# A change to a kernel

A Trainium2 kernel in raw Bass. Each change is traced through the code before it is run; then its result is given, and at the end why.

## The inputs

From the reference program:

~~~python
D_MODEL = 1024
BATCH = 1
SEQ = 512
DEPTH = 2
GRID_W = 64
CTX_LEN = 256
N_MIXERS = 2
N_FNET_LAYERS = (DEPTH + 1) // 2
N_RWKV_LAYERS = DEPTH // 2
N_VRES_LAYERS = N_RWKV_LAYERS - 1
FNET_GROUPS = 4
FNET_GROUP_DIM = D_MODEL // FNET_GROUPS
HEAD_SIZE = 64
N_HEADS = D_MODEL // HEAD_SIZE
D_DECAY_LORA = 64
D_AAA_LORA = 64
D_MV_LORA = 32
D_GATE_LORA = 128
N_DIRS = 2
N_EXPERTS = 16
D_EXPERT = 1024
CAPACITY_FACTOR = 2
NORM_EPS = 1e-6
LNX_EPS = 64e-5
HEAD_DIM = 64
N_GROUP_HEADS = 4
GROUP_WIDTH = N_GROUP_HEADS * HEAD_DIM
MIX_WIDTH = 4 * GROUP_WIDTH
MLA_Q_RANK = 256
MLA_KV_RANK = 128
MLA_NOPE = 64
MLA_ROPE = 32
MLA_V = 64
SWA_KV_HEADS = 2
SWA_WINDOW = 128
IDX_HEADS = 8
IDX_DIM = 32
DSA_TOPK = 256
FOX_HEADS = 4
D_FF = 4 * D_MODEL
ROPE_THETA = 10000.0
Q_BLOCK = 128
EPS = 1e-6
IN_WIDTH = sum(IN_SPLITS)
_drawn_inputs = setup_inputs
def setup_inputs(seed=0):
    out = dict(first_inputs(seed))
    for name, value in second_inputs(seed + 1).items():
        if name != "x":
            out[name + "_2"] = value
    return out
def setup_inputs(seed=0):
    import zlib
    import numpy as np
    out = dict(_drawn_inputs(seed))
    spreads = {}
    factors = {'ada_b': 3.033,
     'fnet_bo': 7.535,
     'rw_w1': 3.38,
     'rw_w2': 3.361,
     'rw_lnx_b': 8.0,
     'mla_q_norm_2': 8.0,
     'mla_kv_norm_2': 5.794,
     'swa_sinks_2': 8.0,
     'fox_b_f_2': 3.88}
    for name, (base, spread) in spreads.items():
        noise = np.random.default_rng([zlib.crc32(name.encode()), seed]).standard_normal(out[name].shape)
        drawn = base * np.exp(spread * noise) if base else spread * noise
        out[name] = __import__('jax').numpy.asarray(drawn.astype(out[name].dtype))
    for name, factor in factors.items():
        out[name] = (out[name] * factor).astype(out[name].dtype)
    return out
~~~

## The kernel

This version passes the check below. Parts that the changes do not touch are left out, as marked.

~~~python
import concourse.bass as bass
from concourse import mybir
from contextlib import ExitStack, contextmanager
import math
import numpy as np
D = 1024
KT = D // 128
NX, NC = 512, 256
NE = 16
CAPX, CAPC = 2 * NX // NE, 2 * NC // NE
FILL = CAPX + CAPC
HALF = 512
RING = 3
ADA_SLABS, FNET_SLABS, EXPERT_SLABS, RWKV_SLABS, LAYER_SLABS = 24, 3, 6, 9, 24
SLABS = ADA_SLABS + FNET_SLABS + 2 * NE * EXPERT_SLABS + RWKV_SLABS + 2 * LAYER_SLABS
WORK = 24 * 1024 + 256 + NX
# ... lines 17 to 32 left out
for _name, _w in [("ident", 128), ("ones", 128), ("headones", 128), ("iota_row", CAPX + CAPC), ("iota_col", 2),
# ... lines 34 to 45 left out
FN = {}
_n = 0
for _name, _w in [("C", 2 * 129), ("S", 2 * 128), ("cx", 2 * 257), ("cc", 129), ("sx", 2 * 255), ("sc", 127), ("alt", 386), ("w128", 1024)]:
    FN[_name] = (_n, _n + _w)
    _n += _w
# ... lines 51 to 57 stand in the diff
RK_PE, RK_DVE, RK_ACT, RK_POOL = [], [], [], []
for _d in range(2):
    _a = 1 - _d
    _z = [("z", _a, _j) for _j in range(1, 12)]
    RK_PE += [("x0", _d, _b) for _b in range(3)]
# ... lines 63 to 98 left out
for _name in RK_PE:
# ... lines 100 to 103 left out
    elif _k in ("x0", "XX", "ar", "bc", "y"):
        RK_READ[_name] = {_xx % 2: [("dve", _name)]}
        _xx += 1
    elif _k in ("mv", "T", "wu"):
        RK_READ[_name] = {2 + _t % 2: [("act", _name)]}
        _t += 1
    elif _k == "z":
# ... lines 111 to 126 left out
ATTENTION = [(_v, _i) for _v in VARIANTS for _i in range(NX // 128)]
# ... lines 128 to 157 left out
AT_BANK, AT_FREE = {}, {}
# ... lines 159 to 172 left out
class Steps:
    def __init__(self, order):
        self.order, self.last = order, 0
    def next(self, *name):
        at = place_in(self.order, name)
        n, self.last = at - self.last, at
        assert n > 0, name
        return n
    def one(self, *name):
        n = self.next(*name)
        assert n == 1, name
        return n
    def rest(self):
        n, self.last = len(self.order) - self.last, 0
        return n
class Tally:
    def __init__(self):
        self.n = 0
        self.loops = []
    def at(self, more=0):
        v = self.n + more
        for i, per in self.loops:
            v = i * per + v
        return v
EX_PE = {
    True: ["xs0", "xs1", "xsc", "putx", "putc", "g0", "u0", "g1", "T0", "u1", "T1", "d0", "d1",
           "sx0", "sx1", "sx2", "sx3", "sc0", "sx4", "sx5", "sx6", "sx7", "sc1"],
    False: ["xs0", "xs1", "putx", "g0", "u0", "g1", "T0", "u1", "T1", "d0", "d1"] + [f"sx{_f}" for _f in range(8)],
}
EX_DVE = {
    True: ["xs0", "xs1", "xsc", "putx", "putc", "hid0", "hid1", "ys0", "ys1",
           "sx0", "sx1", "sx2", "sx3", "sc0", "sx4", "sx5", "sx6", "sx7", "sc1"],
    False: ["xs0", "xs1", "putx", "hid0", "hid1", "ys0", "ys1"] + [f"sx{_f}" for _f in range(8)],
}
EX_ACT = ["g0", "g1", "T0", "T1"]
EX_BANK = {
    True: {
        "xs0": (0, "dve", "sx3", 1), "xs1": (1, "dve", "sc0", 1), "xsc": (2, "dve", "sc0", 1),
        "putx": (3, "dve", "sc1", 1), "putc": (4, "dve", "sx5", 1),
        "g0x": (5, "dve", "sx6", 1), "g0c": (6, "dve", "sx7", 1), "u0x": (7, "dve", "sc1", 1), "u0c": (0, "dve", "xs0", 0),
        "g1x": (1, "dve", "xs1", 0), "g1c": (2, "dve", "xsc", 0), "T0x": (3, "dve", "putx", 0), "T0c": (4, "dve", "putc", 0),
# ... lines 214 to 219 left out
    False: {
        "xs0": (0, "dve", "ys0", 1), "xs1": (1, "act", "T1", 1), "putx": (2, "dve", "ys1", 1),
        "g0x": (3, "dve", "sx5", 1), "u0x": (4, "dve", "sx6", 1), "g1x": (5, "dve", "sx7", 1), "T0x": (6, "dve", "sx3", 1),
        "u1x": (7, "dve", "sx4", 1), "d0x": (0, "dve", "xs0", 0), "T1x": (1, "dve", "xs1", 0), "d1x": (2, "dve", "putx", 0),
        "sx0": (3, "act", "g0", 0), "sx1": (4, "dve", "hid0", 0), "sx2": (5, "act", "g1", 0), "sx3": (6, "act", "T0", 0),
        "sx4": (7, "dve", "hid1", 0), "sx5": (3, "dve", "sx0", 0), "sx6": (4, "dve", "sx1", 0), "sx7": (5, "dve", "sx2", 0),
    },
}
def place_in(order, name):
    return order.index(name) + 1
# ... lines 230 to 237 stand in the diff
    def next(self, name):
        self.t[name].n += 1
        return self.t[name].at()
    def first_bank(self):
        self.bank = 0
        return self.t["filled"].at()
    def reuses(self):
        return self.bank >= self.width
    def reused(self):
        return self.t["filled"].at(1 - self.width)
# ... lines 248 to 264 stand in the diff
        with self.eng.Fori(0, turns) as i:
            for k, t in self.t.items():
                t.loops.append((i, PER.get(name, {}).get(k, 0)))
            yield i
            for k, t in self.t.items():
                t.loops.pop()
                got = t.n - first[k]
                if got and got != PER.get(name, {}).get(k, 0):
                    self.K.wrong.add((name, k, got))
                if got:
                    t.n = first[k] + PER.get(name, {}).get(k, 0) * turns
def build(nc, slabs_d, vecs_d, tabs1_d, tabs2_d, aux_d, lora_d, x_d, ctx_d, out_d, kv_d):
# ... lines 277 to 281 left out
    with stack:
        def sb(name, shape):
            return stack.enter_context(nc.sbuf_tensor(name, shape, f32))
        def sem(name):
            return stack.enter_context(nc.semaphore(name))
        ring = [sb(f"ring{s}", [128, KT, HALF]) for s in range(RING)]
        resx, resc = sb("resx", [128, KT, NX]), sb("resc", [128, KT, NC])
        hx, hc = sb("hx", [128, KT, NX]), sb("hc", [128, KT, NC])
        vecs, tabs1 = sb("vecs_sb", [128, NVEC]), sb("tabs1_sb", [128, NTAB1])
        mod = sb("mod", [128, 2, 6, KT, 2])
        cell = sb("cell", [1, 1])[:, :]
# ... lines 293 to 299 stand in the diff
        ex_filled, ex_drained, ex_drained_act = (sem(n) for n in ("ex_filled", "ex_drained", "ex_drained_act"))
        norm_dve, norm_act, norm_pe, norm_pool = (sem(n) for n in ("norm_dve", "norm_act", "norm_pe", "norm_pool"))
        mix_filled, mix_drained = sem("mix_filled"), sem("mix_drained")
        slab_used, filled, drained, fed, mix_used = (sem(n) for n in ("slab_used", "filled", "drained", "fed", "mix_used"))
        asked, answered, tables_loaded, aux_loaded, stored = (sem(n) for n in ("asked", "answered", "tables_loaded", "aux_loaded", "stored"))
# ... lines 305 to 311 stand in the diff
            return tabs1[:, TAB1[name][0]:TAB1[name][1]]
        def cut(whole, at, *shape):
            n = math.prod(shape)
            v = whole[:, at:at + n]
            if len(shape) == 2:
                v = v.rearrange("p (a b) -> p a b", a=shape[0])
            if len(shape) == 3:
                v = v.rearrange("p (a b c) -> p a b c", a=shape[0], b=shape[1])
            return v
        def flat(t):
            return t[:, :, :].rearrange("p a b -> p (a b)")
# ... lines 323 to 337 left out
        gate_bias = cut(work, WORK - 2 * KT, KT, 2)
# ... lines 339 to 347 left out
        w128, o = cut(work, o, D), o + D
        assert o <= 16384
        ux, uc = cut(work, 16384, KT, NX), cut(work, 16384 + KT * NX, KT, NC)
        wsum = [cut(work, 16384 + 4096 * q, 8, HALF) for q in range(2)]
        o = 16384 + 8192
        nyq, o = cut(work, o, KT, 2), o + 2 * KT
        ghalf, o = cut(work, o, KT, 2), o + 2 * KT
        ngate, o = cut(work, o, KT, 2), o + 2 * KT
# ... lines 356 to 363 stand in the diff
        amax, o = cut(work, o, 6), o + 6
        affT, o = cut(work, o, 768), o + 768
        left, o = cut(work, o, 768), o + 768
# ... lines 367 to 388 stand in the diff
        HG, o = cut(work, o, NX), o + NX
        rw0 = o
        Kst, o = cut(work, o, KT, 768), o + KT * 768
        Vst, o = cut(work, o, KT, 768), o + KT * 768
        mixed3 = [[cut(work, o - KT * 768 + 768 * (2 * j + q), 768) for q in range(2)] for j in range(3)]
# ... lines 394 to 410 left out
        assert o <= WORK, o
# ... lines 412 to 431 left out
        assert o <= rw0 + 2 * KT * 768 + 3 * 768, o
        X, XT = XX[:, 0, :, :], XX[:, 1, :, :]
        lw65, Lx65, Rev65 = (z.rearrange("p (c n) -> p c n", c=NCH) for z in (lw, Lx, Rev))
        hxf, hcf, rcf = flat(hx), flat(hc), flat(resc)
        E0 = ADA_SLABS + FNET_SLABS + NE * EXPERT_SLABS
        ring_a, ring_b = (flat(ring[(E0 + q) % RING]) for q in (5, 6))
# ... lines 438 to 464 left out
        S, o = cut(work, o, HEADS, NX), o + HEADS * NX
        PT, o = cut(work, o, HEADS, NX), o + HEADS * NX
        spare, o = cut(work, o, NX), o + NX
        assert o <= WORK, o
        up = cut(work, o2, 32, NX)
# ... lines 470 to 478 left out
        assert o <= NTAB1, o
# ... lines 480 to 514 left out
        def ex_count(order, l, i, name, first=0):
            per = {c: len(order[c]) if isinstance(order, dict) else len(order) for c in (True, False)}
            names = order[l == 0] if isinstance(order, dict) else order
            return i * per[l == 0] + (first + (NE // 2 * per[True] if l else 0) + place_in(names, name))
# ... lines 519 to 541 left out
        @block.sync
        def _(sp):
            sp.dma_start(vecs[:, :], vecs_d).then_inc(tables_loaded, 16)
            sp.dma_start(tabs1[:, :], tabs1_d).then_inc(tables_loaded, 16)
            sp.dma_start(resx[:, :, :], x_d.rearrange("(k p) t -> p k t", p=128)).then_inc(tables_loaded, 16)
# ... lines 547 to 559 stand in the diff
                            engine, step = others[q]
                            if engine == "act":
                                sp.wait_ge(ex_drained_act, ex_act(l, i, step))
                            else:
                                sp.wait_ge(ex_drained, ex_dve(l, i, step))
# ... lines 565 to 572 stand in the diff
            r0 = e0 + NE * EXPERT_SLABS
            e1 = r0 + RWKV_SLABS
            l0 = e1 + NE * EXPERT_SLABS
            single(0, e0, 0)
            experts(0, e0, 0)
            single(r0, r0 + 3, 48)
            sp.wait_ge(kv_staged, 1)
            sp.dma_start(kv_d[0, 0:KT].rearrange("q p t -> p q t"), Kst).then_inc(kv_stored, 16)
            sp.dma_start(kv_d[0, KT], Kst[:, KT - 1, :]).then_inc(kv_stored, 16)
            single(r0 + 3, r0 + 5, 48)
            sp.wait_ge(kv_staged, 2)
            sp.dma_start(kv_d[1, 0:KT].rearrange("q p t -> p q t"), Vst).then_inc(kv_stored, 16)
            sp.dma_start(kv_d[1, KT], Vst[:, KT - 1, :]).then_inc(kv_stored, 16)
            sp.wait_ge(kv_stored, 64)
            def load_keys(p):
                sp.dma_start(ktile, kv_d[0, p]).then_inc(k_loaded, 16)
                sp.dma_start(wa2, lora_d[p, :, 0:256]).then_inc(k_loaded, 16)
            def load_values(p):
                sp.dma_start(vtile, kv_d[1, p]).then_inc(v_loaded, 16)
            def load_gate(p):
                sp.dma_start(g2p, lora_d[p, :, 256:384]).then_inc(g_loaded, 16)
# ... lines 594 to 596 left out
            with sp.Fori(0, KT) as p:
                sp.wait_ge(*rk_done("dve", p, "ksr"))
                load_keys(p + 1)
                sp.wait_ge(*rk_done("dve", p, "res"))
                load_gate(p)
                sp.wait_ge(*rk_done("dve", p, "bonus"))
                load_values(p + 1)
# ... lines 604 to 610 stand in the diff
        def _(pe):
            me = Side(pe, K)
            t = me.t
            def mm(out, lhsT, rhs, k, n):
                return pe.matmul(out, lhsT, rhs, start=(k == 0), stop=(k == n - 1))
            def square_sum(k, parts):
                pe.wait_ge(norm_act, me.next("na"))
# ... lines 618 to 621 left out
            def scaled(k):
                pe.wait_ge(norm_dve, me.t["nd"].at(k + 1 - KT))
            def shifted(k):
                pe.wait_ge(norm_act, me.t["na"].at(k + 1 - KT))
            def transposed(parts):
# ... lines 627 to 631 left out
                m.then_inc(filled, me.add("filled"))
            def dense(segs, first=None, then=None):
                pe.wait_ge(slab_loaded[me.slot()], me.landed())
                w = me.next_slab()
                for j in range(4):
                    for h, n in segs:
# ... lines 638 to 640 left out
                        for k in range(KT):
                            if first and j == 0:
                                first(k)
                            m = mm(b[:, 0:n], w[:, k, j * 128:(j + 1) * 128], h[:, k, :], k, KT)
                        m.then_inc(filled, me.add("filled"))
# ... lines 646 to 656 left out
            pe.wait_ge(answered, 1)
            pe.wait_ge(fed, me.next("fed"))
            def ada_slab(n):
                pe.wait_ge(slab_loaded[me.slot()], me.landed())
# ... lines 661 to 664 left out
                m.then_inc(filled, me.add("filled"))
                pe.drain().then_inc(slab_used, 1)
            for n in range(RING):
# ... lines 668 to 670 left out
            me.t["na"].n += 1 + KT
            me.t["nd"].n += KT
            with me.loop("ada", ADA_SLABS // RING - 1):
                for n in range(RING):
                    pe.wait_ge(drained, me.t["filled"].at(1 - RING))
                    ada_slab(n)
            pe.wait_ge(fed, me.next("fed"))
            pe.wait_ge(drained, me.first_bank())
            for n in range(0, ADA_SLABS, 4):
# ... lines 680 to 682 left out
                m.then_inc(filled, me.add("filled"))
            pe.wait_ge(drained, me.first_bank())
            pe.wait_ge(slab_loaded[me.slot()], me.landed())
# ... lines 686 to 690 left out
            for pair in range(2):
                for i, (src, at, n, part, _) in enumerate(FN_TILES):
# ... lines 693 to 696 left out
                    for q in range(2):
                        for k in range(2):
                            kt = 4 * pair + 2 * q + k
# ... lines 700 to 704 left out
                    m.then_inc(filled, me.add("filled"))
            pe.wait_ge(fed, me.next("fed"))
            pe.wait_ge(drained, me.first_bank())
            def even(b, of):
# ... lines 709 to 713 left out
                mm(b[0:n, 257:386], of(AE[:, 2, :]), fn("cc"), 1, 2).then_inc(filled, me.add("filled"))
            for g in range(4):
                for part in range(2):
# ... lines 717 to 721 left out
                    else:
                        mm(b[:, 0:255], AO[:, 0, 128 * g:128 * g + 128], fn("sx", 0, 255), 0, 2)
                        mm(b[:, 0:255], AO[0:127, 1, 128 * g:128 * g + 128], fn("sx", 1, 255)[0:127, :], 1, 2)
                        mm(b[:, 255:382], AO[0:127, 2, 128 * g:128 * g + 128], fn("sc")[0:127, :], 0, 1).then_inc(filled, me.add("filled"))
            pe.wait_ge(drained, me.reused())
            even(me.next_bank(), lambda a: a.rearrange("p (g f) -> p g f", g=4)[:, :, 128])
            pe.wait_ge(fed, me.next("fed"))
            pe.wait_ge(drained, me.first_bank())
            me.width = 6
            me.t["slab"].n += 2
            for f in range(KT):
                if f % 4 == 0:
                    pe.wait_ge(norm_pool, 3 + f // 4)
                for part in range(2):
# ... lines 736 to 745 left out
                    m.then_inc(filled, me.add("filled"))
# ... lines 747 to 750 left out
            def moe(l, ctx):
                tiles = 6 if ctx else 4
                W = NX + NC * ctx
                me.t["nd"].n += 2 * KT
                me.t["na"].n += 1 + KT
# ... lines 756 to 761 left out
                for tt in range(tiles):
                    for k in range(KT):
                        if tt == 0:
                            shifted(k)
                        m = mm(b[:, tt * NE:(tt + 1) * NE], htile(k, tt), router[:, l, k, :], k, KT)
                m.then_inc(filled, me.add("filled"))
# ... lines 768 to 770 left out
                pe.wait_ge(fed, me.next("fed"))
# ... lines 772 to 774 left out
                pe.wait_ge(fed, me.next("fed"))
                if me.reuses():
                    pe.wait_ge(drained, me.reused())
                b = me.next_bank()
                for tt in range(tiles):
                    m = pe.transpose(b[:, tt * NE:(tt + 1) * NE], slot[0:NE, tt * 128:(tt + 1) * 128], ident[0:NE, 0:NE])
# ... lines 781 to 786 stand in the diff
                with me.loop("expert_ctx" if ctx else "expert", NE // 2) as i:
                    def bank(name):
                        b, engine, step, before = EX_BANK[ctx][name]
                        if engine == "dve":
                            pe.wait_ge(ex_drained, ex_dve(l, i - before, step))
# ... lines 792 to 804 left out
                    def first_half(bx, bcx, sx, sc):
                        w = slab()
# ... lines 807 to 812 left out
                    def second_half(bx, bcx, sx, sc):
                        w = slab()
# ... lines 815 to 820 left out
                    def turned(h):
                        bx = bank(f"T{h}x")
                        for q in range(4):
                            m = pe.transpose(bx[:, q * 128:(q + 1) * 128], hidx[:, q * 128:(q + 1) * 128], ident)
# ... lines 825 to 829 left out
                    pe.wait_ge(fed, me.t["fed"].at())
                    me.add("fed")
                    for half in range(2):
                        b = bank(f"xs{half}")
                        for q in range(4):
                            f = 4 * half + q
                            for tt in range(4):
                                m = mm(b[:, q * 128:(q + 1) * 128], htok[:, tt, f * 128:(f + 1) * 128], pickx[:, tt, :], tt, 4)
                        m.then_inc(ex_filled, 1)
                    if ctx:
                        b = bank("xsc")
                        for f in range(KT):
                            for tt in range(2):
                                m = mm(b[:, f * 64:(f + 1) * 64], htok[:, 4 + tt, f * 128:(f + 1) * 128], pickc[:, tt, :], tt, 2)
                        m.then_inc(ex_filled, 1)
                    b = bank("putx")
                    for tt in range(4):
                        m = pe.transpose(b[:, tt * 128:(tt + 1) * 128], wpickx[:, tt, :], ident)
# ... lines 848 to 855 left out
                    for h in range(2):
                        for what in "gu":
# ... lines 858 to 862 left out
                            first_half(bx, bcx, xsTx, xsTc)
                            second_half(bx, bcx, xsTx, xsTc)
                    d0x, d0c = bank("d0x"), bank("d0c") if ctx else None
                    pe.wait_ge(ex_drained_act, ex_act(l, i, "T0"))
                    first_half(d0x, d0c, hidTx, hidTc)
# ... lines 868 to 870 left out
                    first_half(d1x, d1c, hidTx, hidTc)
                    pe.wait_ge(ex_drained_act, ex_act(l, i, "T1"))
                    second_half(d0x, d0c, hidTx, hidTc)
                    second_half(d1x, d1c, hidTx, hidTc)
                    pe.wait_ge(ex_drained, ex_dve(l, i, "putc" if ctx else "putx"))
                    for half in range(2):
                        pe.wait_ge(ex_drained, ex_dve(l, i, f"ys{half}"))
                        for f in range(4 * half, 4 * half + 4):
                            mm(bank(f"sx{f}")[:, :], ysx[:, f * 128:(f + 1) * 128], putx, 0, 1).then_inc(ex_filled, 1)
                        if ctx:
                            ba, bb = bank(f"sc{half}a"), bank(f"sc{half}b")
                            for c in range(2):
                                for q, b in ((0, ba), (1, bb)):
                                    rows = slice(64 * q, 64 * q + 64)
                                    m = mm(b[:, c * NC:(c + 1) * NC], ysc[rows, half, c * 128:(c + 1) * 128], putc[rows, :], 0, 1)
# ... lines 886 to 891 stand in the diff
            me.t["na"].n += 1 + KT
            me.t["nd"].n += 2 * KT
            pe.wait_ge(slab_loaded[me.slot()], me.landed())
            lora = me.next_slab()
            results, evicted = 0, {}
            for k in range(KT):
                pe.wait_ge(fed, me.next("fed"))
# ... lines 899 to 908 left out
            for what, half in WIDE:
                pe.wait_ge(slab_loaded[me.slot()], me.landed())
                w = me.next_slab()
                for k in range(KT):
                    pe.wait_ge(fed, me.next("fed"))
# ... lines 914 to 934 left out
            def banks(p, *name, after=()):
# ... lines 936 to 938 left out
                for engine in ("dve", "act", "pool"):
                    order = {"dve": RK_DVE, "act": RK_ACT, "pool": RK_POOL}[engine]
                    last = max(((-step[1], place_in(order, step[2:])) for step in list(after) + freed if step[0] == engine), default=None)
                    if last:
                        pe.wait_ge(*rk_done(engine, p + last[0], *order[last[1] - 1]))
# ... lines 944 to 953 left out
            def turned_values(p):
                pe.wait_ge(v_loaded, p * 16 + 16)
# ... lines 956 to 960 left out
            def lora_products(p, d):
                if d == 0:
                    pe.wait_ge(k_loaded, p * 32 + 64)
# ... lines 964 to 974 left out
            def gate_product(p):
                pe.wait_ge(g_loaded, p * 16 + 16)
# ... lines 977 to 1052 left out
            with me.loop("pair", KT) as p:
# ... lines 1054 to 1086 left out
                assert rk.rest() == 0
# ... lines 1088 to 1098 left out
            for _ in range(2):
                for k in range(KT):
                    square_sum(k, [(sq2, P[0], NX)])
                me.t["na"].n += 1
                me.t["nd"].n += KT
            me.t["na"].n -= 1
            def at_ready(l, *name, after=()):
                for engine, order in (("dve", AT_DVE), ("act", AT_ACT)):
                    last = max((place_in(order, step[1:]) for step in list(after) + AT_FREE.get(name, []) if step[0] == engine), default=0)
                    if last:
                        pe.wait_ge(*at_done(engine, l, *order[last - 1]))
                pe.sem_inc(pe_steps)
                return P[AT_BANK[name]] if name in AT_BANK else None
            def at_slab():
                pe.wait_ge(slab_loaded[me.slot()], me.landed())
                return me.next_slab()
            with me.loop("layer", 2) as l:
# ... lines 1116 to 1147 left out
                def logits(u, pair):
# ... lines 1149 to 1152 left out
                    for h in pair:
                        outs.append(at_ready(l, "L", u, h, after=[("dve", "keep", i)] * (v == "dsa" and i > 0)))
                    for part in range(len(factors(v, 0))):
                        for out, h in zip(outs, pair):
                            q, key = factors(v, h)[part]
                            pe.matmul(out[:, 0:n], q[rows_of(h), 128 * i:128 * i + 128], key[rows_of(h), k0:k1], start=(part == 0), stop=False)
                    for out, h in zip(outs, pair):
# ... lines 1160 to 1188 left out
                me.t["na"].n += 1
                me.t["nd"].n += KT
# ... lines 1191 to 1243 left out
                for tt in range(4):
# ... lines 1245 to 1249 left out
                    elif tt == 1:
                        forgets(0)
                        forgets(1)
                    elif tt == 2:
# ... lines 1254 to 1275 left out
                for u in range(len(ATTENTION)):
                    more = u + 1 < len(ATTENTION)
                    turned(u, 0)
                    turned(u, 1)
                    if more:
# ... lines 1281 to 1287 left out
                    if more:
# ... lines 1289 to 1292 left out
                assert ak.rest() == 0
# ... lines 1294 to 1296 left out
                me.t["na"].n += 1
                me.t["nd"].n += 2 * KT
                pe.wait_ge(drained, me.first_bank())
                for sl in range(8):
                    dense([(hx, NX)], first=scaled if sl == 0 else None)
                pe.wait_ge(fed, me.next("fed"))
                pe.wait_ge(drained, me.first_bank())
                for half in range(2):
                    banks = [me.next_bank() for _ in range(4)]
                    for kg in range(4):
                        pe.wait_ge(slab_loaded[me.slot()], me.landed())
                        w = me.next_slab()
                        for j in range(4):
                            for k in range(KT):
                                m = mm(banks[j][:, :], w[:, k, j * 128:(j + 1) * 128], up[:, kg * KT + k, :], kg * KT + k, 32)
                            if kg == 3:
                                m.then_inc(filled, me.add("filled"))
# ... lines 1314 to 1320 left out
                me.t["nd"].n += KT
        @block.scalar
        def _(act):
            me = Side(act, K)
            t = me.t
            def tile_squares(segs, wait=True):
                for k in range(KT):
                    if wait:
                        act.wait_ge(norm_dve, me.next("nd"))
                    for res, sq in segs:
                        m = act.activation(sq[:, k, :], res[:, k, :], ACT.Square)
                    m.then_inc(norm_act, me.add("na"))
            def root(root, parts):
                act.wait_ge(norm_pe, me.next("np"))
                at = 0
                for b, n in parts:
                    act.activation(root[:, at:at + n], b[:, 0:n], ACT.Ln, bias=tiny, scale=1.0 / D)
                    at += n
                act.drain()
                act.activation(root[:, 0:at], root[:, 0:at], ACT.Exp, scale=-0.5).then_inc(norm_act, me.add("na"))
            def shifts(segs, l, which):
                for k in range(KT):
                    act.wait_ge(norm_dve, me.next("nd"))
                    for h, j in segs:
                        m = act.activation(h[:, k, :], h[:, k, :], ACT.Identity, bias=mod[:, l, 3 * which, k, j:j + 1])
                    m.then_inc(norm_act, me.add("na"))
            both = [(resx, sqx), (resc, sqc)]
            act.wait_ge(tables_loaded, 64)
            act.wait_ge(fed, 1)
            act.activation(cs[:, :, 0:2], vec("c").rearrange("p (k j) -> p k j", j=2), ACT.Silu)
            act.drain().then_inc(answered, me.add("answered"))
# ... lines 1352 to 1354 left out
            act.wait_ge(asked, me.next("asked"))
            for k in range(KT):
                act.activation(hx[:, k, 0:256], hx[:, k, 0:256], ACT.Identity, bias=mod[:, 0, 0, k, 0:1], scale=ghalf[:, k, 0:1])
                act.activation(hx[:, k, 257:512], hx[:, k, 257:512], ACT.Copy, scale=ghalf[:, k, 0:1]).then_inc(norm_act, me.add("na"))
            me.t["nd"].n += KT
# ... lines 1360 to 1362 left out
            act.drain().then_inc(answered, me.add("answered"))
# ... lines 1364 to 1366 left out
            def moe(l, ctx):
                tiles = 6 if ctx else 4
                act.wait_ge(asked, me.next("asked"))
                act.activation(aff[:, 0:tiles, :], aff[:, 0:tiles, :], ACT.Exp)
                act.drain().then_inc(answered, me.add("answered"))
                with me.loop("expert_ctx" if ctx else "expert", NE // 2) as i:
                    def silu(h):
# ... lines 1374 to 1377 left out
                        act.activation(gactx[:, h, :], bx[:, :], ACT.Silu).then_inc(ex_drained_act, 1)
                    def turned(h):
# ... lines 1380 to 1383 left out
                        act.activation(hidTx[:, 4 * h:4 * h + 4, :], ex_bank(l, f"T{h}x")[:, :].rearrange("p (q n) -> p q n", q=4),
# ... lines 1385 to 1416 left out
            def squared_keys(p):
                act.wait_ge(k_loaded, p * 32 + 64)
# ... lines 1419 to 1476 left out
            assert rk.rest() == 0
            with me.loop("pair", KT) as p:
# ... lines 1479 to 1511 left out
                assert rk.rest() == 0
# ... lines 1513 to 1520 left out
            act.wait_ge(asked, me.next("asked"))
# ... lines 1522 to 1525 left out
            with me.loop("layer", 2) as l:
                root(rstd2, [(P[0], NX)])
                me.t["nd"].n += KT
                act.wait_ge(asked, me.next("asked"))
# ... lines 1530 to 1549 left out
                def exponentials(u, pair):
                    v, i = ATTENTION[u]
                    n = span(v, i)[1] - span(v, i)[0]
                    for h in pair:
# ... lines 1554 to 1608 left out
                for u in range(len(ATTENTION)):
                    more = u + 1 < len(ATTENTION)
                    weights_back(u, 0)
                    weights_back(u, 1)
                    if more:
# ... lines 1614 to 1618 left out
                    if more:
                        exponentials(u + 1, (2, 3))
                rows_back(len(ATTENTION) - 1)
                assert ak.rest() == 0
                tile_squares([(resx, sq2)])
                root(rstd2, [(P[0], NX)])
                me.t["nd"].n += KT
                tile_squares([(resx, hx)])
            root(rstd2, [(P[0], NX)])
            for k in range(KT):
                act.wait_ge(norm_dve, me.next("nd"))
# ... lines 1630 to 1632 left out
        def _(v):
            me = Side(v, K)
# ... lines 1635 to 1648 left out
            def rooted():
                me.t["na"].n += KT + 1
                v.wait_ge(norm_act, me.t["na"].at())
            def scaled(segs, root, gain):
                for k in range(KT):
# ... lines 1654 to 1657 left out
                    m.then_inc(norm_dve, me.add("nd"))
# ... lines 1659 to 1662 left out
            v.drain().then_inc(fed, me.add("fed"))
            v.wait_ge(tables_loaded, 64)
            t["answered"].n += 1
            for n in range(RING):
                v.wait_ge(filled, me.next("filled"))
                v.tensor_copy(adarow[:, n * 128:(n + 1) * 128], P[n][:, 0:128])
                v.drain().then_inc(drained, 1)
            with me.loop("ada", ADA_SLABS // RING - 1) as i:
                for n in range(RING):
                    v.wait_ge(filled, me.next("filled"))
                    pass_on()
                    v.tensor_copy(adarow[:, bass.ds((i + 1) * (RING * 128) + n * 128, 128)], P[n][:, 0:128])
                    v.drain().then_inc(drained, 1)
            v.drain().then_inc(fed, me.add("fed"))
            me.first_bank()
            mods = mod[:, :, :, :, :].rearrange("p l j k c -> p (l j k) c")
            for n in range(0, ADA_SLABS, 4):
                v.wait_ge(filled, me.next("filled"))
# ... lines 1681 to 1692 left out
            v.drain().then_inc(asked, me.add("asked"))
            v.wait_ge(norm_pool, 2)
            me.t["na"].n += 1 + 2 * KT
# ... lines 1696 to 1698 left out
            for k in range(KT):
                v.tensor_scalar(hc[:, k, 0:128], hc[:, k, 0:128], ghalf[:, k, 1:2], mod[:, 0, 0, k, 1:2], ALU.mult, ALU.add)
                v.tensor_scalar(hc[:, k, 129:256], hc[:, k, 129:256], ghalf[:, k, 1:2], None, ALU.mult).then_inc(norm_dve, me.add("nd"))
            me.first_bank()
            for pair in range(2):
                for _, _, n, part, j in FN_TILES:
                    v.wait_ge(filled, me.next("filled"))
                    b = me.next_bank()
                    w = 256 if part is AO else 258
                    dst = part[0:n, w * pair:w * pair + w] if j is None else part[0:n, j, w * pair:w * pair + w]
                    v.tensor_copy(dst, b[0:n, 0:w]).then_inc(drained, 1)
            v.drain().then_inc(fed, me.add("fed"))
            me.first_bank()
            for g in range(4):
                for dst, n in ((FE, 386), (FO, 382)):
                    v.wait_ge(filled, me.next("filled"))
                    b = me.next_bank()
                    v.tensor_copy(dst[:, g, :], b[:, 0:n]).then_inc(drained, 1)
            v.wait_ge(filled, me.next("filled"))
            v.tensor_copy(FM[0:4, :], me.next_bank()[0:4, 0:386]).then_inc(drained, 1)
            v.drain().then_inc(fed, me.add("fed"))
            me.first_bank()
            me.width = 6
            v.wait_ge(answered, me.next("answered"))
            for f in range(KT):
                for part in range(2):
                    v.wait_ge(filled, me.next("filled"))
                    b = me.next_bank()
                    for res, n, j, at in ((resx, NX, 0, 0), (resc, NC, 1, (257, 255)[part])):
                        half = n // 2
                        first, last = res[:, f, part:half + 1 - part], res[:, f, n - 1:half:-1]
# ... lines 1730 to 1735 left out
                d.then_inc(norm_dve, me.add("nd"))
            me.width = 8
            def moe(l, ctx):
# ... lines 1739 to 1745 left out
                v.wait_ge(filled, me.next("filled"))
# ... lines 1747 to 1753 left out
                v.drain().then_inc(asked, me.add("asked"))
                v.wait_ge(answered, me.next("answered"))
# ... lines 1756 to 1760 left out
                v.drain().then_inc(fed, me.add("fed"))
                for tile_ in range(tiles):
                    for half in range(2):
                        v.wait_ge(filled, me.next("filled"))
# ... lines 1765 to 1767 left out
                v.wait_ge(filled, me.next("filled"))
# ... lines 1769 to 1771 left out
                if ctx:
                    v.wait_ge(filled, me.next("filled"))
# ... lines 1774 to 1794 left out
                v.drain().then_inc(fed, me.add("fed"))
                v.wait_ge(filled, me.next("filled"))
# ... lines 1797 to 1815 left out
                if ctx:
                    picks(0).then_inc(ex_drained, len(EX_DVE[True]))
                    v.drain().then_inc(fed, me.add("fed"))
                else:
                    picks(0).then_inc(fed, me.add("fed"))
                with me.loop("expert_ctx" if ctx else "expert", NE // 2) as e:
                    for half in range(2):
                        v.wait_ge(ex_filled, ex_pe(l, e, f"xs{half}"))
                        v.tensor_copy(xsTx[:, 4 * half:4 * half + 4, :], ex_bank(l, f"xs{half}")[:, :].rearrange("p (q n) -> p q n", q=4)).then_inc(ex_drained, 1)
# ... lines 1825 to 1827 left out
                    v.wait_ge(ex_filled, ex_pe(l, e, "putx"))
                    v.tensor_copy(putx, ex_bank(l, "putx")[:, :]).then_inc(ex_drained, 1)
# ... lines 1830 to 1832 left out
                    picks(e * 2 + 2).then_inc(fed, me.add("fed"))
                    for h in range(2):
# ... lines 1835 to 1839 left out
                        v.tensor_tensor(hidx, gactx[:, h, :], bx[:, :], ALU.mult).then_inc(ex_drained, 1)
                    for half in range(2):
# ... lines 1842 to 1845 left out
                        v.tensor_copy(ysx[:, at:at + 512], bx[:, :]).then_inc(ex_drained, 1)
# ... lines 1847 to 1886 left out
            for k in range(KT):
                v.wait_ge(norm_act, me.t["na"].at(k + 1 - KT))
# ... lines 1889 to 1894 left out
                m.then_inc(fed, me.add("fed"))
            results = len(LORA)
            for turn, (what, half) in enumerate(WIDE):
                for k in range(KT):
                    shifted(k)
                    v.drain()
                    if k >= 2 or (turn and k == 0):
                        v.wait_ge(mix_used, (turn + 1) * (KT - 1) + max(k - 1, 0))
                    elif turn:
                        v.wait_ge(mix_filled, results)
                    mixture(mixed[k % 2], MIX[what], k).then_inc(fed, me.add("fed"))
# ... lines 1906 to 2017 left out
            v.wait_ge(k_loaded, 32)
# ... lines 2019 to 2083 left out
            for f in range(KT):
                v.wait_ge(filled, me.next("filled"))
                b = me.next_bank()
                v.scalar_tensor_tensor(resx[:, f, :], b[:, :], mod[:, 1, 2, f, 0:1], resx[:, f, :], ALU.mult, ALU.add).then_inc(norm_dve, me.add("nd"))
            v.drain().then_inc(drained, KT)
            moe(1, False)
            v.drain().then_inc(asked, me.add("asked"))
# ... lines 2091 to 2094 left out
            with me.loop("layer", 2) as l:
# ... lines 2096 to 2149 left out
                v.drain().then_inc(asked, me.add("asked"))
# ... lines 2151 to 2228 left out
                for f in range(KT):
                    v.wait_ge(filled, me.next("filled"))
                    b = me.next_bank()
                    v.tensor_tensor(resx[:, f, :], resx[:, f, :], b[:, :], ALU.add).then_inc(norm_dve, me.add("nd"))
# ... lines 2233 to 2236 left out
                for f in range(32):
                    v.wait_ge(filled, me.next("filled"))
# ... lines 2239 to 2242 left out
                v.drain().then_inc(fed, me.add("fed"))
                me.first_bank()
                for f in range(KT):
                    v.wait_ge(filled, me.next("filled"))
                    b = me.next_bank()
                    v.tensor_tensor(resx[:, f, :], resx[:, f, :], b[:, :], ALU.add).then_inc(norm_dve, me.add("nd"))
# ... lines 2249 to 2252 left out
        def _(pool):
# ... lines 2254 to 2267 left out
            pool.wait_ge(slab_loaded[me.slot()], me.landed())
            pool.tensor_copy(w128[0:4, :], flat(me.next_slab())[0:4, FN["w128"][0]:FN["w128"][1]])
            for half in range(2):
                pool.wait_ge(slab_loaded[me.slot()], me.landed())
# ... lines 2272 to 2309 left out
def shape_tables():
# ... lines 2311 to 2351 left out
    first = np.zeros((128, 4096))
    def put(name, a, w):
        lo = FN[name][0]
        for j, at in enumerate(range(0, a.shape[0], 128)):
# ... lines 2356 to 2361 left out
    for name, T, at in (("x", 512, 0), ("c", 256, 257)):
# ... lines 2363 to 2369 left out
def lay_out(i):
# ... lines 2371 to 2382 left out
    def moe(l):
        nonlocal n
        for e in range(0, NE, 2):
# ... lines 2386 to 2395 left out
            first = n
# ... lines 2397 to 2422 left out
    order = np.concatenate([dv[128:], cw, df, cqi, np.zeros(116, int), np.tile(cki, 4), acq, ackv, np.tile(akr, 4), bk, bq[swap],
                            bv, cv, dv[:128], cq, ck, dq, dk])
# ... lines 2425 to 2476 left out
~~~

## The check

Each version is built for the chip and then run in the instruction-level simulator with its race detector on. The run must end, and the outputs must be finite and agree with the reference within bounds. A version can fail by a data race, a semaphore race, a deadlock, NaN or inf, wrong values, a read of memory that it has not written, or a refusal by the build. The simulator fills memory that was never written with NaN and refuses most reads of bytes that still belong to an earlier tile.

## Change 1, to the kernel above

~~~diff
--- before.py
+++ after.py
@@ -51,7 +51,7 @@
 assert _n <= 4096
 PER = {
     "expert_ctx": dict(slab=12, fed=1),
-    "expert": dict(slab=12, fed=1),
+    "expert": dict(slab=6, more=6, fed=1),
     "layer": dict(slab=24, filled=48, fed=1, asked=1, answered=0, nd=32, na=18, np=2),
     "ada": dict(slab=3, filled=3, fed=0, asked=0, answered=0),
 }
@@ -230,8 +230,9 @@
 class Side:
     def __init__(self, eng, K):
         self.eng, self.K = eng, K
-        self.t = {k: Tally() for k in ("slab", "filled", "fed", "asked", "answered", "nd", "na", "np")}
+        self.t = {k: Tally() for k in ("slab", "filled", "fed", "asked", "answered", "nd", "na", "np", "more")}
         self.bank, self.width = 0, 8
+        self.doubled = False
     def add(self, name):
         self.t[name].n += 1
         return 1
@@ -248,17 +249,21 @@
     def next_bank(self):
         self.bank += 1
         return self.K.banks[(self.bank - 1) % self.width]
+    def source(self):
+        return "more" if self.doubled and (self.t["slab"].n + self.t["more"].n) % (2 * RING) >= RING else "slab"
     def slot(self):
-        return self.t["slab"].n % RING
+        name = self.source()
+        return self.t[name].n % RING + (RING if name == "more" else 0)
     def landed(self):
-        turn = self.t["slab"]
+        turn = self.t[self.source()]
         v = 16 * (turn.n // RING + 1)
         for i, per in turn.loops:
             v = i * (16 * per // RING) + v
         return v
     def next_slab(self):
-        self.t["slab"].n += 1
-        return self.K.ring[(self.t["slab"].n - 1) % RING]
+        at = self.slot()
+        self.t[self.source()].n += 1
+        return self.K.ring[at]
     @contextmanager
     def loop(self, name, turns):
         first = {k: t.n for k, t in self.t.items()}
@@ -293,7 +298,7 @@
         tiny = sb("tiny", [128, 1])[:, :]
         work = sb("work", [128, WORK])
         P = [stack.enter_context(nc.psum_tensor(f"bank{i}", [128, 512], f32)) for i in range(8)]
-        slab_loaded = [sem(f"slab_loaded{s}") for s in range(RING)]
+        slab_loaded = [sem(f"slab_loaded{s}") for s in range(2 * RING)]
         at_pe, at_dve, at_act, pe_steps = (sem(n) for n in ("at_pe", "at_dve", "at_act", "pe_steps"))
         rk_pe, rk_dve, rk_act, rk_pool = (sem(n) for n in ("rk_pe", "rk_dve", "rk_act", "rk_pool"))
         kv_staged, kv_stored, k_loaded, v_loaded, g_loaded = (sem(n) for n in ("kv_staged", "kv_stored", "k_loaded", "v_loaded", "g_loaded"))
@@ -305,7 +310,6 @@
         class K:
             wrong = set()
             banks = P
-        K.ring = ring
         def vec(name):
             return vecs[:, VEC[name][0]:VEC[name][1]]
         def tab(name):
@@ -356,8 +360,7 @@
         assert o <= WORK - 2 * KT
         FN_TILES = [(hx, 0, 128, AE, 0), (hx, 128, 128, AE, 1), (hx, 257, 128, AO, 0), (hx, 385, 127, AO, 1),
                     (hc, 0, 128, AE, 2), (hc, 129, 127, AO, 2), (nyq, 0, 2, AN, None)]
-        htok = cut(work, 0, 6, D)
-        o = 6 * D
+        o = 0
         aff_wide, o = cut(work, o, 6, NE + 2), o + 6 * (NE + 2)
         stok, o = cut(work, o, 6, NE + 2), o + 6 * (NE + 2)
         aff = aff_wide[:, :, 0:NE]
@@ -367,22 +370,25 @@
         slot, o = cut(work, o, 768), o + 768
         top8, o = cut(work, o, 8), o + 8
         pickx, o = cut(work, o, 4, 2 * CAPX), o + 8 * CAPX
+        wpickx, o = cut(work, o, 4, 2 * CAPX), o + 8 * CAPX
+        xsTx, o = cut(work, o, KT, 2 * CAPX), o + KT * 2 * CAPX
+        gactx, o = cut(work, o, 2, HALF), o + 2 * HALF
+        hidx, o = cut(work, o, HALF), o + HALF
+        hidTx, o = cut(work, o, KT, 2 * CAPX), o + KT * 2 * CAPX
+        putx, o = cut(work, o, NX), o + NX
+        ysx, ones768, o = cut(work, o, D), cut(work, o, 768), o + D
+        htok, o = cut(work, o, 6, D), o + 6 * D
+        assert o - 2 * D <= WORK - RING * KT * HALF
         pickc, o = cut(work, o, 2, 2 * CAPC), o + 4 * CAPC
-        wpickx, o = cut(work, o, 4, 2 * CAPX), o + 8 * CAPX
         wpickc, o = cut(work, o, 2, 2 * CAPC), o + 4 * CAPC
-        xsTx, o = cut(work, o, KT, 2 * CAPX), o + KT * 2 * CAPX
         xsTc, o = cut(work, o, KT, 2 * CAPC), o + KT * 2 * CAPC
-        gactx, o = cut(work, o, 2, HALF), o + 2 * HALF
         gactc, o = cut(work, o, 2, HALF // 2), o + HALF
-        hidx, o = cut(work, o, HALF), o + HALF
         hidc, o = cut(work, o, HALF // 2), o + HALF // 2
-        hidTx, o = cut(work, o, KT, 2 * CAPX), o + KT * 2 * CAPX
         hidTc, o = cut(work, o, KT, 2 * CAPC), o + KT * 2 * CAPC
-        putx, o = cut(work, o, NX), o + NX
         putc, o = cut(work, o, NC), o + NC
-        ysx, o = cut(work, o, D), o + D
         ysc, o = cut(work, o, 2, HALF // 2), o + HALF
-        ones768, o = cut(work, o, 768), o + 768
+        assert o <= WORK
+        K.ring = ring + [cut(work, WORK - (RING - q) * KT * HALF, KT, HALF) for q in range(RING)]
         Rx, o = cut(work, 0, KT + 2, NX), (KT + 1) * NX
         HW, o = cut(work, o, 768), o + 768
         HA, o = cut(work, o, 768), o + 768
@@ -547,13 +553,17 @@
             sp.dma_start(resc[:, :, :], ctx_d.rearrange("(k p) t -> p k t", p=128)).then_inc(tables_loaded, 16)
             def load(n, first=None):
                 sp.dma_start(flat(ring[n % RING]), slabs_d[n] if first is None else slabs_d[first]).then_inc(slab_loaded[n % RING], 16)
+            def load_six(n, first):
+                at = n % (2 * RING)
+                sp.dma_start(K.ring[at].rearrange("p a b -> p (a b)") if at >= RING else flat(ring[at]), slabs_d[first]).then_inc(slab_loaded[at], 16)
             def single(first, last, apart):
                 for n in range(first, last):
                     sp.wait_ge(slab_used, n + 1 - apart)
                     load(n + RING)
             def experts(l, first, apart):
+                ahead = RING if l == 0 else 2 * RING
                 others = {1: ("act", "g0"), 3: ("dve", "hid0"), 5: ("act", "g1"), 7: ("dve", "hid1"), 10: ("dve", "ys0"), 11: ("dve", "ys1")}
-                with sp.Fori(0, NE // 2) as i:
+                def pair(i, last=False):
                     by_pe = 0
                     for q in range(12):
                         if q in others:
@@ -565,8 +575,15 @@
                         else:
                             by_pe += 1
                             sp.wait_ge(slab_used, i * 6 + (first - apart + by_pe))
-                        n = first + q + RING
-                        load(n, i * 12 + n)
+                        n = first + q + ahead
+                        if l == 0:
+                            load(n, i * 12 + n)
+                        elif not last or q < 9:
+                            load_six(n, i * 12 + n)
+                with sp.Fori(0, NE // 2 - l) as i:
+                    pair(i)
+                if l:
+                    pair(NE // 2 - 1, True)
             for n in range(RING):
                 load(n)
             e0 = ADA_SLABS + FNET_SLABS
@@ -604,7 +621,9 @@
             sp.wait_ge(slab_used, r0 + 7 - 48)
             load(r0 + 5 + RING)
             load(r0 + 6 + RING)
-            single(r0 + 7, e1, 48)
+            for n in range(RING):
+                load_six(e1 + RING + n, e1 + RING + n)
+            single(r0 + 7, r0 + 9, 48)
             experts(1, e1, 48)
             single(l0, SLABS - RING, 96)
         @block.tensor
@@ -781,6 +800,8 @@
                 m.then_inc(filled, me.add("filled"))
                 pe.wait_ge(fed, me.next("fed"))
                 pe.wait_ge(drained, me.first_bank())
+                me.doubled = l == 1
+                assert not me.doubled or me.t["slab"].n % (2 * RING) == 0
                 def slab():
                     pe.wait_ge(slab_loaded[me.slot()], me.landed())
                     return me.next_slab()
@@ -886,6 +907,7 @@
                             m.then_inc(ex_filled, 1)
                 pe.wait_ge(ex_drained, ex_dve(l, NE // 2 - 1, "sc1" if ctx else "sx7"))
                 me.first_bank()
+                me.doubled = False
             moe(0, True)
             for k in range(KT):
                 square_sum(k, [(sqx, P[6], NX), (sqc, P[7], NC)])
~~~

### Trace

1. Hunks in order.
- `PER["expert"]` becomes slab=6, more=6.
- `Side` gains a tally `more` and a flag `doubled`.
- `source`, `slot`, `landed` and `next_slab` choose between the two tallies.
- `slab_loaded` grows from 3 to 6 semaphores.
- `K.ring` moves below the work layout and gets three views over the top of `work`.
- The expert layout in `work` is reordered: `htok` leaves column 0, `ones768` shares `ysx`, and the context-only tiles come last.
- SP gains `load_six`, and `experts` gets `ahead` and a peeled last pair for l=1.
- SP loads three extra slabs before `single(r0 + 7, r0 + 9, 48)`.
- PE sets `doubled` inside `moe` and clears it at the end.

2. Constants. E0 = 24+3+96 = 123, r0 = 123, e1 = 132, l0 = 228, SLABS = 276. The PE count at moe(1) is 24+3+96+9 = 132, and 132 % 6 = 0, so the new assert holds. `loop` restores n = first + per*turns, so moe(0) still adds 12*8 = 96.

3. Does PE pick the slot that SP filled?
- At 132 the total % 6 is 0, so the source is slab with slots 132%3, 133%3, 134%3 = 0, 1, 2.
- At 135 the total % 6 is 3, so the source is more with n=0, 1, 2 and slots 3, 4, 5.
- At 138 slab.n is 135, slot 0 again.
- SP uses `at = n % (2 * RING)`: 135 gives 3 and 138 gives 0. They agree.
- A trip is 12 slabs, so the phase is the same in each trip.

4. Semaphore values. Slabs 0..131 put 44 loads on slot 0, so slab 132 is the 45th.
- `landed` gives 16*(132//3+1) = 16*45.
- Slab 138 gives 16*(135//3+1) = 16*46.
- A trip adds i*(16*6//3) = 32i, and each slot receives two loads per trip.
- Slot 3 starts at 16*(0//3+1) = 16, and slab 135 is its first load.
- In the middle trip i=3, slab 168 has slot 0 and value 16*45+96 = 16*51. Loads on slot 0 up to 168 are 44 + 7 = 51.
- After the loop slab.n = 180 and more.n = 48. Slab 228 wants slot 0 at 16*61, and slot 0 has 44+16 = 60 before it.

The PE side closes.

5. SP loads, first trip. q=0 waits slab_used >= 132-48+1 = 85 and loads 138 into slot 0, which slab 132 held. q=1 waits for ACT step g0 and loads 139 into slot 1. The freed slab and the new slab differ by 6, so they share a slot for every q.

Last trip, i=7: n = 138+q and index 84+138+q = 222+q. q=0..5 loads 222..227. q=6, 7, 8 give at = 144%6, 145%6, 146%6 = 0, 1, 2 and slabs 228, 229, 230. q=9..11 load nothing but keep their waits. `single(l0, ...)` then loads 231 after slab_used 133, that is, slab 228. Nothing is loaded twice or skipped, and no slot above 2 is filled for the layers.

The waits stay reachable: each load follows a use of a slab that was already loaded.

6. Were 132..137 all loaded before use? `load(r0 + 6 + RING)` is 132, `load_six` covers 135, 136, 137, and `single(130, 132)` loads 133 and 134. All are present.

7. Space in columns.
- Two times 108 gives 216; amax 222; affT 990; left 1758; slot 2526; top8 2534.
- pickx 3046, wpickx 3558, xsTx 4582, gactx 5606, hidx 6118, hidTx 7142, putx 7654, ysx 8678, htok 14822.
- Minus 2048 this is 12774. The upper ring starts at 25344-12288 = 13056, so the assert holds with 282 columns (1128 bytes).
- Context tiles add 128+128+512+512+256+512+256+512, to 17638, below 25344.

For l=1 `tiles` is 4, so htok ends at 8678+4096 = 12774 and the context tiles are not used. moe(1) stays below the slabs in its named tiles. SBUF itself does not grow.

8. `ones768` over `ysx`. `ysx` is written in the expert loop at ys0 and ys1. Could moe(1) read `ones768` stale? Its old columns, 17638..18406, lay inside Vst, so RWKV already destroyed them between the two calls, and a passing version had to write it anew for moe(1). Its writer and readers are in lines left out. If its reads all belong to the routing before `picks(0)`, the alias is harmless. The 768 columns fit in 1024.

9. Operands. The upper ring entries are access patterns from `cut`: dim 0 steps a row of `work`, then 512 and 1. The dtype is f32 and the start is element aligned. `load_six` merges a contiguous view. Pool's `flat(me.next_slab())` runs with `doubled` False and receives a tensor. In `pair(NE // 2 - 1, True)` i is an int, which the step formulas accept.

10. Early loads into `work` columns 13056..25344. These overlap Vst and the pair scratch, which `assert o <= rw0 + 2 * KT * 768 + 3 * 768` bounds. Who is still there? SP has passed rk "bonus" of p=7 and `slab_used >= r0 + 7 - 48` = 82. The pair output may still be in progress on DVE, ACT and PE, and `load_values(p + 1)` for p=7 may still be landing in `vtile`. The Trainium skill's DMA page says two DMAs on one queue are not ordered, so SP's own issue order closes nothing.

The deciding line is where PE raises the seventh RWKV slab_used. The same wait releases ring_a = ring[(123+5)%3] = ring[2] and ring_b = ring[0], which are also pair scratch, for slabs 131 and 132. One lumped wait after the pair loop fits an increment placed after the pairs finish. That line is left out, as is the address of `vtile`. This stays open and is not shown to be a fault.

11. What else lies in the upper columns during moe(1)? `gate_bias` sits at 25328 and belongs to the FNet part. `sq2` and `rstd2` are in omitted lines. The pair output may be in Rx, columns 0..5119, below 13056, but its line is not printed. In moe(0) no slab is placed there, since `load` uses `ring[n % RING]`.

12. Layer work after moe(1): PE passes `pe.wait_ge(ex_drained, ex_dve(l, NE // 2 - 1, ...))` after its last slab reads. DVE's sx7 step follows those matmuls through ex_filled, so later DVE writers are ordered after the slot 3..5 reads.

13. Weighing. Slots, values, load indices, the peeled tail and the column totals all agree. The riskiest new access is the DMA of slabs 135..137 over the RWKV scratch; the printed line that guards it is `sp.wait_ge(slab_used, r0 + 7 - 48)`, whose strength rests on an unseen increment. If it fails, a data race comes first. The printed lines show no fault, so the forecast is a pass with that reservation.

Verdict before the run: it passes the check (chance of passing: 62 in 100).

### Result

The version failed with a data race.

~~~text
RaceCondition: Single-core race (core 0)
WRITE(work) without proper synchronization with prior op WRITE(work) that updates v_loaded to 144, but this WRITE only waited on v_loaded >= 128. Both are SDMA packets (numbered per (queue, engine) ring, over the whole run, in the order their producers registered them): prior is packets on HWDGE queue of SP (qSPDynamicHW) engines 0,1,2,3,4,5,6,7,8,9,10,11,12,13,14,15 (#174 on engine 0); current is packets on HWDGE queue of SP (qSPDynamicHW) engines 0,1,2,3,4,5,6,7,8,9,10,11,12,13,14,15 (#179 on engine 0): same ring (engine 0), but no packet from #174 up to (not including) #179 carries DMB or W [cut]
Prior Instruction I-308 :  SP DMACopy out=[dt.float32@work_set+22016:[[25344, 128], [1, 768]], R64[SP_bcreg0_lo:SP_bcreg0_hi]] in=[dt.float32@kv_set:R[SP_tmp_306][[768, 128], [1, 768]], R64[SP_bcreg0_lo:SP_bcreg0_hi]] queue=qSPDynamicHW mode=Copy oob_is_err=True cce_op=AluOpType.bypass single_packet=False ant_dge_precooked=True  update:S[v_loaded]+=16
Current Instruction I-316 :  SP DMACopy out=[dt.float32@work_set+21248:[[25344, 128], [1, 4096]]] in=[dt.float32@slabs_set+71827456:[[4096, 128], [1, 4096]]] queue=qSPDynamicHW mode=Copy oob_is_err=True cce_op=AluOpType.bypass single_packet=False ant_dge_precooked=True  update:S[slab_loaded5]+=16
~~~

## Trying a fix

Step 10 found this: the prior write is `load_values(p + 1)` at p=7, columns 22016 to 22783, raising `v_loaded` to 144. I-316, slab 137, covers 21248 to 25343 after only 128. SP can wait for 144 before `load_six`; issue order alone would not supply that.

~~~diff
--- before.py
+++ after.py
@@ -622,4 +622,5 @@
             load(r0 + 5 + RING)
             load(r0 + 6 + RING)
+            sp.wait_ge(v_loaded, (KT + 1) * 16)
             for n in range(RING):
                 load_six(e1 + RING + n, e1 + RING + n)
~~~

Nine value loads of 16 give 144, the count the message itself names, so the wait ends and orders slab 137 after the last of them. Nothing in it depends on a later slab, so no deadlock is added, and no space changes. The remaining risk is a second overlap in the upper columns: other pair scratch, or a norm tile of the second routing, in left-out lines. Slabs 135 and 136 were issued before the report without one, which favours a pass. Chance of passing: 72 in 100.

The patched version passed the check.

The run confirms that the wait for the ninth value copy ends and that no further race shows in the check; the patched version was not run on a chip. It cures the fault. SP now holds slabs 135 to 137, and the loads after them, until that copy lands; slabs 131 and 132 stay ahead of the wait. Leaving out the copy issued at p=7, which no printed wait on `v_loaded` reached before the patch, is another way, untried; it rests on no left-out line using that copy.

## Why change 1 failed

The deciding rule is in the Trainium skill's DMA page: writes of DMAs on one engine and queue are unordered, and only the full semaphore count shows landing. Before the change no slab went into `work`, and the old expert tiles ended at column 18406, below the value tile. On a chip the late copy could leave stale values inside slab 137 (not run).

The trace in hindsight. Step 10 named the right pair and rightly said that SP's issue order closes nothing. It then went wrong with "The deciding line is where PE raises the seventh RWKV slab_used."

An engine's progress covers one of SP's DMAs only if that engine, or something it waited on, has waited for the DMA's full count, or for that of a later DMA on the same queue and engines. The loop's last value copy serves p+1 = 8, and the printed PE wait, `pe.wait_ge(v_loaded, p * 16 + 16)`, reaches at p=7 only the copies serving p=0..7. The calls that give it p are left out, but the 128 in the message agrees. The ninth goes unawaited wherever the increment stands. The patched version leaves that increment alone and passes.

Step 10 was also wrong that the assert it quotes bounds the pair scratch. With `rw0` at 6656 that bound is column 21248, and the value tile in the message starts at 22016, beyond it.

The address of `vtile` was not printed, but the new views take the top 12288 columns of `work`, where pair scratch was probable; that called for a race forecast. Step 13 repeated the error by resting the guard's strength on an unseen increment. The counts of steps 2 to 7 hold on recount.

To carry over. When a DMA is moved early onto scratch that a prefetch loop fills, count the prefetches issued against the highest completion value whose wait is ordered before the moved DMA; a last prefetch on SP's queue without a consumer needs, before the moved DMA, its own wait or one for a later DMA on the same queue and engines, or must be left out.
